# Two-layer transformer forward pass with mixed attention, memory attention and experts

A Trainium2 kernel in Tile, and a series of changes to it. Each change is traced through the code, then its result is given.

The kernel keeps 256 tokens of width 1024 in `self.h` and passes them through attention blocks, a dense feed-forward and a mixture of experts. Weights stream through `raw` tiles in a fixed plan and are split into high and low float32r halves, so that `mm3` and `project` form each product from three matmuls. `norm_x` writes two normalised `xs` tiles, calls an optional `fill()`, in which the memory projection `mem_kv` runs, and then transposes the `xs` tiles on the tensor engine. The matmuls of `mm`, the transposes of `transpose` and the table preloads of `exp_tables` go through `keep_in_program_order`, and under `tasks.run` generator tasks decide in which order the code issues them. Tile orders the rest by data dependence and by the slots of each tag: `npool` has two `xs` slots, `small` has four per tag, and `mh` and `ml` have one each.

## The inputs

The reference program's inputs, by name, type and shape:

~~~text
x: float32 [1, 256, 1024]
p: float32 [2, 1, 256, 256]
norm_mix: float32 [2, 1024]
w_in: float32 [2, 1024, 3332]
b_forget: float32 [2, 4]
lambda_q1: float32 [2, 64]
lambda_k1: float32 [2, 64]
lambda_q2: float32 [2, 64]
lambda_k2: float32 [2, 64]
diff_subln: float32 [2, 128]
ret_gn: float32 [2, 256]
w_out: float32 [2, 1024, 1024]
norm_ffn: float32 [2, 1024]
dense_w_gate: float32 [1, 1024, 2816]
dense_w_up: float32 [1, 1024, 2816]
dense_w_down: float32 [1, 2816, 1024]
router: float32 [1, 1024, 8]
moe_w_gate: float32 [1, 8, 1024, 3584]
moe_w_up: float32 [1, 8, 1024, 3584]
moe_w_down: float32 [1, 8, 3584, 1024]
ple_norm: float32 [2, 1024]
ple_gate: float32 [2, 1024, 1024]
ple_proj: float32 [2, 256, 1024]
final_norm: float32 [1024]
mem_2: float32 [1, 256, 1024]
positions_2: int32 [1, 256]
norm_g_2: float32 [2, 1024]
w_in_2: float32 [2, 1024, 5120]
w_out_2: float32 [2, 1536, 1024]
moba_q_norm_2: float32 [2, 64]
moba_k_norm_2: float32 [2, 64]
hgrn_lb_logits_2: float32 [2, 512]
hgrn_o_norm_2: float32 [2, 128]
mem_norm_g_2: float32 [2, 1024]
w_mem_kv_2: float32 [2, 1024, 1024]
mem_q_norm_2: float32 [2, 128]
mem_k_norm_2: float32 [2, 128]
~~~

## The kernel

This version passes the check below. Parts that the changes do not touch are left out, as marked.

~~~python
import math
from contextlib import ExitStack
import numpy as np
import concourse.bass as bass
import concourse.tile as tile
from concourse import mybir
from concourse.bass import ds
F32 = mybir.dt.float32
F32R = mybir.dt.float32r
BF16 = mybir.dt.bfloat16
I32 = mybir.dt.int32
U8 = mybir.dt.uint8
AF = mybir.ActivationFunctionType
ALU = mybir.AluOpType
AX = mybir.AxisListType
PSUM = bass.MemoryType.PSUM
P = 128
S = 256
D = 1024
NT = S // P
KT = D // P
DEPTH = 2
NF_DENSE = 2816 // 256
NE = 8
NF_EXP = 3584 // 256
CAP = 128
EPS = 1e-6
NEG = -1e30
PW = 2080
HW = PW // 2
RAW = 5
AHEAD = 2
MIX_W = 18
SECOND_W = 20
CAUSAL = (slice(0, P), slice(P, 3 * P))
LEVELS = (64, 32, 16, 8, 4, 2, 1)
# ... lines 37 to 86 left out
def _cols(w):
    k, c = w.shape
    return w.reshape(k // P, P, c // 256, 256).transpose(2, 1, 0, 3).reshape(c // 256, P, -1)
def _rows(w):
    f, c = w.shape
    return w.reshape(f // 256, 2, P, c).transpose(0, 2, 1, 3).reshape(f // 256, P, -1)
W_IN_PARTS = {"qa": (0, 2), "ka": (512, 2), "va": (1024, 2), "qb": (1536, 1), "kb": (1792, 1),
# ... lines 94 to 96 left out
def _layout(inp):
# ... lines 98 to 100 left out
    o["pT"] = a["p"].reshape(DEPTH, S, 2, P).transpose(0, 3, 2, 1).reshape(DEPTH, P, 2 * S)
    o["memT"] = a["mem_2"].reshape(S, KT, P).transpose(2, 1, 0).reshape(P, KT * S)
    o["mem"] = a["mem_2"].reshape(NT, P, D).transpose(1, 0, 2).reshape(P, NT * D)
    o["pos"] = a["positions_2"].reshape(NT, P).transpose(1, 0)
    for k in ("norm_mix", "norm_ffn", "ple_norm", "final_norm", "b_forget", "lambda_q1", "lambda_k1",
              "lambda_q2", "lambda_k2", "diff_subln", "ret_gn", "norm_g_2", "moba_q_norm_2",
              "moba_k_norm_2", "hgrn_o_norm_2"):
        o[k] = a[k]
    o["mem_gT"] = a["mem_norm_g_2"].reshape(DEPTH, KT, P).transpose(0, 2, 1)
    o["lbT"] = a["hgrn_lb_logits_2"].reshape(DEPTH, 4, P).transpose(2, 0, 1).reshape(P, DEPTH * 4)
    o["mqT"] = a["mem_q_norm_2"].transpose(1, 0)
# ... lines 112 to 115 left out
    for n, (c0, k) in W_IN_PARTS.items():
        o["w_" + n] = np.stack([_cols(w[i][:, c0:c0 + 256 * k]) for i in range(DEPTH)])
    o["w_vf"] = w[:, :, 2048:2308].reshape(DEPTH, KT, P, 260).transpose(0, 2, 1, 3).reshape(DEPTH, P, -1)
    w = a["w_in_2"]
    for n, (c0, k) in W_IN2_PARTS.items():
# ... lines 121 to 128 left out
    o["d_down"] = _rows(a["dense_w_down"][0])
    o["router"] = a["router"][0].reshape(KT, P, NE).transpose(1, 0, 2).reshape(P, KT * NE)
    o["e_gate"] = np.stack([_cols(a["moe_w_gate"][0, e]) for e in range(NE)])
    o["e_up"] = np.stack([_cols(a["moe_w_up"][0, e]) for e in range(NE)])
    o["e_down"] = np.stack([_rows(a["moe_w_down"][0, e]) for e in range(NE)])
    return {k: np.ascontiguousarray(v) for k, v in o.items()}
class Weights:
    def __init__(self, nc, raw_pool, split_pool):
        self.nc, self.raw_pool, self.split_pool = nc, raw_pool, split_pool
        self.plan, self.raw, self.halves = [], {}, {}
        self.pos = self.sent = self.done = 0
    def add(self, key, ap, split=True):
        self.plan.append((key, ap, split))
    def pump(self, upto):
        while self.sent < min(upto, len(self.plan)):
            ap = self.plan[self.sent][1]
            raw = self.raw_pool.tile([P, PW], F32, tag="raw", name=f"raw_{self.sent}")
            self.nc.sync.dma_start(raw[:, : ap.shape[1]], ap)
            self.raw[self.sent] = raw
            self.sent += 1
    def split_upto(self, half):
        while self.done <= half and self.done // 2 < len(self.plan):
# ... lines 151 to 153 left out
            if split:
                n = ap.shape[1] // 2
                raw = self.raw[i][:, k * n:(k + 1) * n]
                wh = self.split_pool.tile([P, HW], F32R, tag="wh", name=f"wh_{i}_{k}")
                wl = self.split_pool.tile([P, HW], F32R, tag="wl", name=f"wl_{i}_{k}")
# ... lines 159 to 164 left out
    def next(self, key):
        want, ap, split = self.plan[self.pos]
        assert want == key, (want, key)
        self.pos += 1
        return self.pos - 1, ap.shape[1], split
    def take_raw(self, key):
        i, n, split = self.next(key)
        assert not split
        self.split_upto(2 * i + 1)
        return self.raw.pop(i)[:, :n]
    def take(self, key, k):
        i, _, split = self.next(key)
        assert split
        self.split_upto(2 * i + 1 + AHEAD)
        parts = []
        for j in range(2):
            wh, wl = (t.rearrange("p (k c) -> p k c", k=k // 2) for t in self.halves.pop(2 * i + j))
            parts += [(wh[:, n, :], wl[:, n, :]) for n in range(k // 2)]
        return parts
class Done:
    def __init__(self, n=1):
        self.left, self.time = n, 0.0
    def set(self, time):
        self.left -= 1
        self.time = max(self.time, time)
class Tasks:
    def __init__(self):
        self.clock, self.active, self.free = 0.0, [], {}
    def spawn(self, gen):
        self.active.append([self.clock, gen])
    def acquire(self, what, n=1):
        while self.free[what] < n:
            yield None
        self.free[what] -= n
    def release(self, what, n=1):
        self.free[what] += n
    def need(self, done):
        while done.left > 0 or done.time > self.clock:
            yield None
    def step(self, entry):
        try:
            lat = next(entry[1])
        except StopIteration:
            return None
        if lat is None:
            return False
        entry[0] = self.clock + lat
        return True
# ... lines 213 to 236 left out
class Net:
    def __init__(self, ctx, tc, io):
        self.tc, self.nc, self.io = tc, tc.nc, io
        pool = lambda name, bufs, **kw: ctx.enter_context(tc.tile_pool(name=name, bufs=bufs, **kw))
# ... lines 241 to 244 left out
        self.xpool = pool("xpool", 1)
        self.npool = pool("npool", 2)
        self.small_pool = pool("small", 4)
        self.pmm = pool("pmm", 3, space=PSUM)
        self.pacc = pool("pacc", 3, space=PSUM)
# ... lines 250 to 253 left out
    def t(self, pool, shape, tag, dt=F32, bufs=None):
        self.uid += 1
        kw = {} if bufs is None else {"bufs": bufs}
        return pool.tile(list(shape), dt, tag=tag, name=f"{tag}_{self.uid}", **kw)
    def wt(self, *free, dt=F32):
        n = int(np.prod(free))
        a = self.t(self.work, [P, 512], "w", dt)[:, :n]
        if len(free) == 2:
            a = a.rearrange("p (a b) -> p a b", a=free[0])
        elif len(free) == 3:
            a = a.rearrange("p (a b c) -> p a b c", a=free[0], b=free[1])
        return a
    def small(self, n, tag, dt=F32):
        return self.t(self.small_pool, [P, 8], tag, dt)[:, :n]
    def mm_ps(self):
        return self.t(self.pmm, [P, 512], "mm")
    def acc_ps(self):
        return self.t(self.pacc, [P, 512], "acc")
    def at_ps(self):
        return self.t(self.pat, [P, 512], "at")
    def const(self, pool, name):
        o, n = C_OFFS[name]
        c = self.t(pool, [P, n], "c_" + name, bufs=1)
        self.nc.sync.dma_start(c, self.io["cst"][:, o:o + n])
        return c
    def row(self, pool, ap, n, tag):
        r = self.t(pool, [P, n], tag, bufs=1)
        self.nc.sync.dma_start(r, ap.partition_broadcast(P))
        return r
    def load(self, pool, ap, n, tag, dt=F32):
        r = self.t(pool, [P, n], tag, dt, bufs=1)
        self.nc.sync.dma_start(r, ap)
        return r
    def setup(self):
        nc = self.nc
        self.exp_tables()
        self.h = self.t(self.cpool, [P, NT, D], "h")
        nc.sync.dma_start(self.h[:, 0, :], self.io["x"][:P, :])
        self.ident = self.const(self.cpool, "ident")
        nc.sync.dma_start(self.h[:, 1, :], self.io["x"][P:, :])
        self.tri = self.const(self.cpool, "tri")
        self.causal = self.t(self.cpool, [P, P], "causal_bf", BF16)
        self.ident_bf = self.t(self.cpool, [P, P], "ident_bf", BF16)
        with self.tc.tile_pool(name="setup", bufs=1) as sp:
            nc.vector.tensor_copy(self.causal, self.const(sp, "causal"))
        nc.vector.tensor_copy(self.ident_bf, self.ident)
        self.eps = self.t(self.cpool, [P, 1], "eps")
        nc.vector.memset(self.eps, EPS)
        self.one = self.t(self.cpool, [P, 1], "one")
        nc.vector.memset(self.one, 1.0)
        self.km = [self.t(self.cpool, [P, 4, S], f"km{l}") for l in range(DEPTH)]
        self.vm = [self.t(self.cpool, [P, NT, 512], f"vm{l}") for l in range(DEPTH)]
        self.rmem = self.t(self.cpool, [P, NT], "rmem")
    def stage(self, name, bufs):
        ctx = ExitStack()
        self.work = ctx.enter_context(self.tc.tile_pool(name=name, bufs=bufs))
        return ctx
    def mm(self, out, lhsT, rhs, start, stop):
        self.tc.keep_in_program_order(self.nc.tensor.matmul(out, lhsT, rhs, start=start, stop=stop))
        n = int(np.prod(rhs.shape[1:]))
        per = {F32: 3.33, F32R: 0.422, BF16: 0.422}[rhs.dtype]
        self.tasks.clock += max(n * per, 53.0 if rhs.dtype == BF16 else 107.0)
    def mm3(self, out, a, b, start=True, stop=True):
        (ah, al), (bh, bl) = a, b
        self.mm(out, ah, bh, start, False)
        self.mm(out, ah, bl, False, False)
        self.mm(out, al, bh, False, stop)
    def transpose(self, out, in_):
        self.tc.keep_in_program_order(self.nc.tensor.transpose(out, in_, self.ident))
        self.tasks.clock += 213.0
    def transposes(self, blocks):
        tp = self.at_ps()
        for j, b in enumerate(blocks):
            self.transpose(tp[:, j * P:(j + 1) * P], b)
        return tp
    def exp_tables(self):
        ins = self.nc.scalar.preload_act_table_set("natural_log_exp_and_others")
        self.tc.keep_in_program_order(ins)
    def silu(self, out, src):
        self.nc.scalar.activation(out, src, AF.Silu)
        self.exp_tables()
    def rstd(self, ss, n, width):
        nc = self.nc
        ln, r = self.small(n, "ln"), self.small(n, "rstd")
        nc.scalar.activation(ln, ss, AF.Ln, bias=self.eps, scale=1.0 / width)
        nc.scalar.activation(r, ln, AF.Exp, scale=-0.5)
        return r
    def split(self, hi, lo, src, scale=None):
        nc = self.nc
        if scale is None:
            nc.scalar.activation(hi, src, AF.Copy)
            nc.vector.tensor_tensor(lo, src, hi.bitcast(F32), op=ALU.subtract)
        else:
            nc.scalar.activation(hi, src, AF.Copy, scale=scale)
            nc.vector.scalar_tensor_tensor(lo, src, scale, hi.bitcast(F32), op0=ALU.mult, op1=ALU.subtract)
    def split_tile(self, src, *free, scale=None):
        hi, lo = self.wt(*free, dt=F32R), self.wt(*free, dt=F32R)
        self.split(hi, lo, src, scale)
        return hi, lo
    def norm_gain(self, ap):
        return self.row(self.npool, ap, D, "gain")
    def rms_tok(self, src, gain):
        nc = self.nc
        ss = self.small(1, "ss")
        xs = self.t(self.npool, [P, D], "xs")
        nc.scalar.activation(xs, src, AF.Square, accum_out=ss)
        r = self.rstd(ss, 1, D)
        nc.vector.scalar_tensor_tensor(xs, src, r, gain, op0=ALU.mult, op1=ALU.mult)
        return xs
    def norm_T(self, xs, tt, xh, xl):
        for g in range(2):
            tp = self.transposes([xs[:, kt * P:(kt + 1) * P] for kt in range(4 * g, 4 * g + 4)])
            sl = (slice(None), slice(4 * g, 4 * g + 4), slice(tt * P, (tt + 1) * P))
            self.split(xh[sl], xl[sl], tp.rearrange("p (k t) -> p k t", k=4))
    def norm_x(self, gain_ap, fill=None):
        xh = self.t(self.xpool, [P, KT, S], "xh", F32R)
        xl = self.t(self.xpool, [P, KT, S], "xl", F32R)
        gain = self.norm_gain(gain_ap)
        self.exp_tables()
        xs = [self.rms_tok(self.h[:, tt, :], gain) for tt in range(NT)]
        if fill is not None:
            fill()
        for tt in range(NT):
            self.norm_T(xs[tt], tt, xh, xl)
        return xh, xl
    def project(self, out, pairs, start=True, stop=True):
        last = len(pairs) - 1
        for k, ((ah, al), (bh, bl), w) in enumerate(pairs):
            self.mm(out, ah, bh, start and k == 0, False)
            self.mm(out, *((ah, bl) if w == 0 else (al, bh)), False, False)
        for k, ((ah, al), (bh, bl), w) in enumerate(pairs):
            self.mm(out, *((al, bh) if w == 0 else (ah, bl)), False, stop and k == last)
    def fm(self, out, w, x, c):
        cs = slice(c * P, (c + 1) * P)
        self.project(out, [((wh[:, cs], wl[:, cs]), (x[0][:, k, :], x[1][:, k, :]), 0) for k, (wh, wl) in enumerate(w)])
    def tm(self, out, x, w, tt, cs=slice(None), start=True, stop=True):
        ts_ = slice(tt * P, (tt + 1) * P)
        pairs = [((x[0][:, k, ts_], x[1][:, k, ts_]), (wh[:, cs], wl[:, cs]), 1) for k, (wh, wl) in enumerate(w)]
        self.project(out, pairs, start, stop)
    def fm_piece(self, key, x):
        w = self.w.take(key, KT)
        ps = self.mm_ps().rearrange("p (c t) -> p c t", c=2)
        for c in range(2):
            self.fm(ps[:, c, :], w, x, c)
            yield 0.0
        return ps
    def tm_piece(self, key, x):
        w = self.w.take(key, KT)
        ps = self.mm_ps().rearrange("p (t c) -> p t c", t=2)
        for tt in range(NT):
            self.tm(ps[:, tt, :], x, w, tt)
            yield 0.0
        return ps
# ... lines 407 to 418 left out
    def softmax(self, scs, cols):
        nc = self.nc
        n = len(scs) * len(cols)
        nmx, sm, rs = self.small(n, "nmx"), self.small(n, "sm"), self.small(n, "rs")
        ps = []
        for j, sc in enumerate(scs):
            p = self.wt(512)
            for m, cs in enumerate(cols):
                k = j * len(cols) + m
                nc.vector.tensor_reduce(nmx[:, k:k + 1], sc[:, cs], axis=AX.X, op=ALU.max, negate=True)
                nc.scalar.activation(p[:, cs], sc[:, cs], AF.Exp, bias=nmx[:, k:k + 1], accum_out=sm[:, k:k + 1])
            ps.append(p)
        nc.vector.reciprocal(rs, sm)
        return ps, rs
    def normalise(self, ps, rs, cols):
        for j, p in enumerate(ps):
            for m, cs in enumerate(cols):
                k = j * len(cols) + m
                self.nc.vector.tensor_scalar(p[:, cs], p[:, cs], rs[:, k:k + 1], None, op0=ALU.mult)
    def causal_scores(self, q, k, j, extra=None):
        sc = self.acc_ps()
        pr = slice(64 * j, 64 * j + 64)
        for tt, cs in enumerate(CAUSAL):
            nk = (tt + 1) * P
            self.mm3(sc[:, cs], [a[pr, tt * P:nk] for a in q], [a[pr, :nk] for a in k], True, False)
            if extra is not None:
                extra(sc[:, cs], pr, nk)
            self.mm(sc[:, cs.stop - P:cs.stop], self.ident_bf, self.causal, False, True)
        return sc
    def causal_values(self, out, v, pT):
        f = lambda a, b0, b1: a[:, b0:b1, :].rearrange("p b q -> p (b q)")
        self.mm3(out, [a[:, 0, :] for a in v], [f(a, 0, 2) for a in pT], True, False)
        self.mm3(out[:, P:], [a[:, 1, :] for a in v], [f(a, 2, 3) for a in pT], False, True)
# ... lines 452 to 469 left out
    def plan_mix(self, i):
        io, add = self.io, self.w.add
        col = lambda n, g=0: add(f"{n}{g}", io["w_" + n][i, g])
        out = lambda g: add(f"out{g}", io["w_out"][i, g])
        for g in range(2):
            col("qa", g), col("ka", g), col("va", g)
        add("vf0", io["w_vf"][i])
        col("qb"), col("kb"), out(0)
        col("qc"), col("kc"), col("vc"), out(1)
        col("gc"), out(2), out(3)
    def plan_mem_x(self):
        self.w.add("mem", self.io["mem"], False)
        self.w.add("memT0", self.io["memT"], False)
    def plan_kv(self, layer, j):
        self.w.add(f"kv{layer}{j}", self.io["w_mem_kv"][layer, j])
    def diff_head(self, d, q, k, va, lam, sub, y, done):
# ... lines 486 to 489 left out
        (p, p1), rs = self.softmax(scs, CAUSAL)
        lr = self.small(2, "lr")
        nc.vector.tensor_scalar(lr, rs[:, 2:4], lam, None, op0=ALU.mult)
        for tt, cs in enumerate(CAUSAL):
# ... lines 494 to 505 left out
        self.mm3(ops[:, P:S], pb(2), vb(1), False, True)
        o, ss = self.wt(NT, P), self.small(NT, "ss")
        for tt in range(NT):
            nc.scalar.activation(o[:, tt, :], ops[:, tt * P:(tt + 1) * P], AF.Square, accum_out=ss[:, tt:tt + 1])
        r = self.rstd(ss, NT, P)
        for tt in range(NT):
            nc.vector.scalar_tensor_tensor(o[:, tt, :], ops[:, tt * P:(tt + 1) * P], r[:, tt:tt + 1], sub,
# ... lines 513 to 517 left out
    def fox_decay(self, i, z):
# ... lines 519 to 522 left out
        nc.vector.scalar_tensor_tensor(a, z, -1.0, z, op0=ALU.mult, op1=ALU.max)
        nc.scalar.activation(a, a, AF.Exp, scale=-1.0)
        nc.scalar.activation(a, a, AF.Ln, bias=self.one)
        for c0 in range(0, P, 32):
            nc.vector.scalar_tensor_tensor(lf[:, :, c0:c0 + 4], z, 0.0, a, op0=ALU.min, op1=ALU.subtract)
# ... lines 528 to 550 left out
    def pair_T(self, a):
        tp = self.transposes([a[:, tt, c * P:(c + 1) * P] for c in range(2) for tt in range(NT)])
        return self.split_tile(tp.rearrange("p (c t) -> p c t", c=2), 2, S)
    def retention(self, qr, kr, vc, gam, gate, y, done):
# ... lines 555 to 584 left out
        bc = lambda a: a.unsqueeze(2).to_broadcast([P, 8, 64])
        mu, var = self.small(8, "mu"), self.small(8, "var")
        nc.vector.tensor_reduce(mu, o, axis=AX.X, op=ALU.add)
        nc.vector.tensor_scalar(mu, mu, 1.0 / 64, None, op0=ALU.mult)
        oc, sq = self.wt(8, 64), self.wt(8, 64)
        nc.vector.tensor_tensor(oc, o, bc(mu), op=ALU.subtract)
        nc.scalar.activation(sq, oc, AF.Square)
        nc.vector.tensor_reduce(var, sq, axis=AX.X, op=ALU.add)
        r = self.rstd(var, 8, 64)
        nc.vector.tensor_tensor(oc, oc, bc(r), op=ALU.mult)
        yield from tasks.need(gate[1])
# ... lines 596 to 601 left out
    def lam(self, i):
        nc, pool = self.nc, self.work
        lam_init = 0.8 - 0.6 * math.exp(-0.3 * i)
        e = self.small(2, "lam")
        for k in range(2):
            q = self.row(pool, self.io[f"lambda_q{k + 1}"][i], 64, f"lq{k}")
            kk = self.row(pool, self.io[f"lambda_k{k + 1}"][i], 64, f"lk{k}")
            nc.vector.scalar_tensor_tensor(q, q, 1.0, kk, op0=ALU.mult, op1=ALU.mult, accum_out=e[:, k:k + 1])
        nc.scalar.activation(e, e, AF.Exp)
        neg = self.t(pool, [P, 1], "nlam", bufs=1)
        nc.vector.tensor_tensor(neg, e[:, 1:2], e[:, 0:1], op=ALU.subtract)
# ... lines 613 to 616 left out
    def mix_stream(self, i, x):
# ... lines 618 to 631 left out
        for g in range(2):
            q = self.split_tile((yield from self.fm_piece(f"qa{g}", x)), 2, S, scale=0.125)
            k = self.split_tile((yield from self.fm_piece(f"ka{g}", x)), 2, S)
            va = self.split_tile((yield from self.tm_piece(f"va{g}", x)), NT, 256)
            ys.append(new_y())
            dones.append(Done(2))
            for d in range(2):
                tasks.spawn(self.diff_head(d, [a[:, d, :] for a in q], [a[:, d, :] for a in k],
                                           [a[:, :, d * P:(d + 1) * P] for a in va], lam, sub, ys[g], dones[g]))
        w = self.w.take("vf0", KT)
        vh, vl = self.wt(NT, 256, dt=F32R), self.wt(NT, 256, dt=F32R)
        z = self.t(pool, [P, NT, 4], "fz", bufs=1)
# ... lines 644 to 650 left out
        def decay():
            cum[0] = yield from self.fox_decay(i, z)
            cum[1].set(tasks.clock)
        tasks.spawn(decay())
        q = self.split_tile((yield from self.fm_piece("qb0", x)), 2, S, scale=0.125)
        k = self.split_tile((yield from self.fm_piece("kb0", x)), 2, S)
        ys.append(new_y())
        dones.append(Done(2))
        for c in range(2):
            def pair(c=c, y=ys[2], done=dones[2]):
                yield from tasks.need(cum[1])
                def extra(out, pr, nk):
                    h = 2 * c + pr.start // 64
                    self.mm(out, nsel[pr, h, :], cum[0][pr, :nk], False, False)
                def finish(out):
                    for j in range(2):
                        pr = slice(64 * j, 64 * j + 64)
                        self.split(y[0][pr, c, :], y[1][pr, c, :], out[pr, S * j:S * j + S])
                    done.set(tasks.clock + 1500.0)
                yield from self.causal_pair([a[:, c, :] for a in q], [a[:, c, :] for a in k],
                                            [a[:, :, c * P:(c + 1) * P] for a in (vh, vl)], extra, finish)
            tasks.spawn(pair())
        yield from tasks.need(dones[0])
        yield from self.add_rows([("out0", ys[0])])
        qr = self.rotated((yield from self.tm_piece("qc0", x)), rc, rsn)
        kr = self.rotated((yield from self.tm_piece("kc0", x)), rc, rsn)
        vc = self.wt(NT, 256)
        nc.scalar.activation(vc, (yield from self.tm_piece("vc0", x)), AF.Copy)
        ys.append(new_y())
        dones.append(Done())
        gate = [None, Done()]
        tasks.spawn(self.retention(qr, kr, vc, gam, gate, ys[3], dones[3]))
        yield from tasks.need(dones[1])
        yield from self.add_rows([("out1", ys[1])])
        gate[0] = self.wt(NT, 256)
        self.silu(gate[0], (yield from self.tm_piece("gc0", x)))
        nc.gpsimd.tensor_tensor(gate[0], gate[0], gn.unsqueeze(1).to_broadcast([P, NT, 256]), op=ALU.mult)
        gate[1].set(tasks.clock + 2500.0)
        yield from tasks.need(dones[2])
        yield from tasks.need(dones[3])
        yield from self.add_rows([("out2", ys[2]), ("out3", ys[3])])
    def mix(self, i, fill=None):
        x = self.norm_x(self.io["norm_mix"][i], fill)
        with self.stage(f"mix{i}", MIX_W):
            self.tasks.run(self.mix_stream(i, x))
    def plan_kv(self, layer, pieces):
        if layer == 0 and 0 in pieces:
            self.w.add("mem", self.io["mem"], False)
        if 0 in pieces:
            self.w.add(f"memT{layer}", self.io["memT"], False)
        for j in pieces:
            self.w.add(f"kv{layer}{j}", self.io["w_mem_kv"][layer, j])
    def mem_kv(self, layer, pieces):
        nc, tasks = self.nc, self.tasks
        if 0 in pieces:
            self.mx = [self.t(self.mpool, [P, KT, S], f"m{n}", F32R, bufs=1) for n in "hl"]
        if layer == 0 and 0 in pieces:
            mem = self.w.take_raw("mem").rearrange("p (t d) -> p t d", t=NT)
            ss = self.small(NT, "ssm")
            for tt in range(NT):
                junk = self.mx[tt].rearrange("p k t -> p (k t)")[:, :D]
                nc.scalar.activation(junk, mem[:, tt, :], AF.Square, accum_out=ss[:, tt:tt + 1])
            nc.vector.tensor_copy(self.rmem, self.rstd(ss, NT, D))
        if 0 in pieces:
            g = self.load(self.mpool, self.io["mem_gT"][layer], KT, f"mem_gT{layer}")
            self.gk = self.load(self.mpool, self.io["mkT"], DEPTH, f"mkT{layer}")
            raw = self.w.take_raw(f"memT{layer}").rearrange("p (k t) -> p k t", k=KT)
            nc.vector.tensor_tensor(raw, raw, g.unsqueeze(2).to_broadcast([P, KT, S]), op=ALU.mult)
            self.split(*self.mx, raw)
        for j in pieces:
            ps = yield from self.tm_piece(f"kv{layer}{j}", self.mx)
            r = lambda tt: self.rmem[:, tt:tt + 1]
            if j >= 2:
                for tt in range(NT):
                    nc.scalar.activation(self.vm[layer][:, tt, 256 * j - 512:256 * j - 256], ps[:, tt, :], AF.Copy, scale=r(tt))
                continue
            k = self.t(self.mpool, [P, NT, 2, P], "mk", bufs=1)
            for tt in range(NT):
                nc.scalar.activation(k[:, tt], ps[:, tt, :].rearrange("p (h d) -> p h d", h=2), AF.Copy, scale=r(tt))
            def finish(j=j, k=k):
                x = self.head_norm(k.rearrange("p t h d -> p (t h) d"), self.mpool, "mkn")
                yield 3000.0
                tp = self.transposes([x[:, 2 * tt + c, :] for c in range(2) for tt in range(NT)])
                nc.vector.tensor_scalar(self.km[layer][:, 2 * j:2 * j + 2, :], tp.rearrange("p (c t) -> p c t", c=2),
                                        self.gk[:, layer:layer + 1], None, op0=ALU.mult)
            tasks.spawn(finish())
    def head_norm(self, src, pool=None, tag="w"):
        nc = self.nc
        n, d = src.shape[1:]
        pool = pool or self.work
        sq, xn = (self.t(pool, [P, 512], t_).rearrange("p (n d) -> p n d", n=n) for t_ in (tag, tag if tag == "w" else tag + "2"))
        ss = self.small(n, "hss")
        nc.scalar.activation(sq, src, AF.Square)
        nc.vector.tensor_reduce(ss, sq, axis=AX.X, op=ALU.add)
        r = self.rstd(ss, n, d)
        nc.vector.tensor_tensor(xn, src, r.unsqueeze(2).to_broadcast([P, n, d]), op=ALU.mult)
        return xn
    def plan_ffn(self):
        for j in range(NF_DENSE + 1):
            if j < NF_DENSE:
                self.w.add(f"g{j}", self.io["d_gate"][j])
                self.w.add(f"u{j}", self.io["d_up"][j])
            if j > 0:
                self.w.add(f"d{j - 1}", self.io["d_down"][j - 1])
    def ffn(self, fill=None):
        nc = self.nc
        x = self.norm_x(self.io["norm_ffn"][0], fill)
        with self.stage("ffn", 10):
            self.tasks.run(self.ffn_stream(x))
    def ffn_stream(self, x):
        nc = self.nc
        acc = [[self.acc_ps(), self.acc_ps()], [self.acc_ps(), self.at_ps()]]
        prev = None
        for j in range(NF_DENSE + 1):
            if j < NF_DENSE:
                gp = yield from self.fm_piece(f"g{j}", x)
                up = yield from self.fm_piece(f"u{j}", x)
            if prev is not None:
                w = self.w.take(f"d{j - 1}", 2)
                for tt in range(NT):
                    for c in range(2):
                        cs = slice(512 * c, 512 * c + 512)
                        self.tm(acc[tt][c], prev, w, tt, cs, j == 1, j == NF_DENSE)
            if j < NF_DENSE:
                sg = self.wt(2, S)
                nc.scalar.activation(sg, gp, AF.Silu)
                nc.vector.tensor_tensor(sg, sg, up, op=ALU.mult)
                prev = self.split_tile(sg, 2, S)
        for tt in range(NT):
# ... lines 780 to 782 left out
    def plan_ple_proj(self, i):
        self.w.add(f"ple_proj{i}", self.io["ple_proj"][i, 0])
    def plan_ple(self, i):
        for j in range(4):
            self.w.add(f"ple{j}", self.io["ple_gate"][i, j])
    def ple_stream(self, i, x, pp):
        nc = self.nc
        for j in range(4):
            ps = yield from self.tm_piece(f"ple{j}", x)
            cs = slice(256 * j, 256 * j + 256)
            sg = self.wt(NT, 256)
            nc.scalar.activation(sg, ps, AF.Sigmoid)
            nc.vector.tensor_tensor(sg, sg, pp[:, :, cs], op=ALU.mult)
            nc.vector.tensor_tensor(self.h[:, :, cs], self.h[:, :, cs], sg, op=ALU.add)
# ... lines 797 to 815 left out
    def final(self):
        nc = self.nc
        gain = self.norm_gain(self.io["final_norm"])
        self.exp_tables()
        for tt in range(NT):
            xs = self.rms_tok(self.h[:, tt, :], gain)
            nc.scalar.activation(self.h[:, tt, :], xs, AF.Copy)
    def plan_moe(self):
        last = None
        for e in range(NE):
            for c in range(NF_EXP):
                self.w.add(f"eg{e}_{c}", self.io["e_gate"][e, c])
                self.w.add(f"eu{e}_{c}", self.io["e_up"][e, c])
                if last is not None:
                    self.w.add("ed%d_%d" % last, self.io["e_down"][last])
                last = (e, c)
        self.w.add("ed%d_%d" % last, self.io["e_down"][last])
    def route(self, xs, rw, low, stri, ones):
        nc, pool = self.nc, self.work
        lg = self.t(pool, [P, NT, NE], "lg", bufs=1)
# ... lines 836 to 838 left out
        for tt in range(NT):
            ps = self.mm_ps()
            xTs = []
            for g in range(2):
                tp = self.transposes([xs[tt][:, kt * P:(kt + 1) * P] for kt in range(4 * g, 4 * g + 4)])
                xT = self.wt(4, P)
                nc.scalar.activation(xT, tp.rearrange("p (k t) -> p k t", k=4), AF.Copy)
                xTs.append(xT)
            for kt in range(KT):
                self.mm(ps[:, :NE], xTs[kt // 4][:, kt % 4, :], rw[:, kt * NE:(kt + 1) * NE], kt == 0, kt == KT - 1)
            nc.vector.tensor_copy(lg[:, tt, :], ps[:, :NE])
            oth = lg[:, tt:tt + 1, :].to_broadcast(sh)
# ... lines 851 to 866 left out
        nc.vector.tensor_scalar(slot, slot, -1.0, None, op0=ALU.add)
        nmx, sm, rs = self.small(NT, "nmx"), self.small(NT, "sm"), self.small(NT, "rs")
        nc.vector.tensor_reduce(nmx, lg, axis=AX.X, op=ALU.max, negate=True)
        gates = self.t(pool, [P, NT, NE], "gates", bufs=1)
        for tt in range(NT):
            nc.scalar.activation(gates[:, tt, :], lg[:, tt, :], AF.Exp, bias=nmx[:, tt:tt + 1])
        nc.vector.tensor_tensor(gates, gates, sel, op=ALU.mult)
        nc.vector.tensor_reduce(sm, gates, axis=AX.X, op=ALU.add)
# ... lines 875 to 881 left out
    def one_hot(self, slot, iota, e):
        pe = self.wt(NT, P, dt=F32R)
        for tt in range(NT):
            self.nc.vector.tensor_scalar(pe[:, tt, :], iota, slot[:, tt, e:e + 1], None, op0=ALU.is_equal)
        return pe
# ... lines 887 to 897 left out
    def expert_inputs(self, xn, pe, e):
        nc = self.nc
        both = self.t(self.xpool, [P, KT, S], "xh" if e % 2 == 0 else "xl", F32R)
        x = (both[:, :, :P], both[:, :, P:])
        for half in range(2):
# ... lines 903 to 909 left out
    def moe(self, fill=None):
        nc = self.nc
        with self.stage("moe", 14):
            pool = self.work
            gain = self.norm_gain(self.io["norm_ffn"][1])
            rw = self.load(pool, self.io["router"], KT * NE, "rw")
            low, stri, iota = (self.const(pool, n) for n in ("low", "stri", "iota"))
            ones = self.t(pool, [P, P], "ones", bufs=1)
            nc.vector.memset(ones, 1.0)
            self.w.split_upto(2 * self.w.pos)
            self.exp_tables()
            xs = [self.rms_tok(self.h[:, tt, :], gain) for tt in range(NT)]
            if fill is not None:
                fill()
            gates, slot, most = self.route(xs, rw, low, stri, ones)
            xn = [self.t(pool, [P, NT, D], n, F32R, bufs=1) for n in ("xnh", "xnl")]
            for tt in range(NT):
                self.split(xn[0][:, tt, :], xn[1][:, tt, :], xs[tt])
            for _ in self.expert_inputs(xn, self.one_hot(slot, iota, 0), 0):
                pass
# ... lines 930 to 932 left out
    def expert_loop(self, xn, gates, slot, iota):
        nc = self.nc
        last = scatter = inputs = None
        for n in range(NE * NF_EXP + 1):
            e, c = divmod(n, NF_EXP)
            if e < NE:
                if c == 0:
                    x, pT = self.expert
                gu = self.mm_ps().rearrange("p (a f) -> p a f", a=2)
                self.tm(gu[:, 0, :], x, self.w.take(f"eg{e}_{c}", KT), 0)
                self.tm(gu[:, 1, :], x, self.w.take(f"eu{e}_{c}", KT), 0)
                sg = self.wt(256)
                nc.scalar.activation(sg, gu[:, 0, :], AF.Silu)
# ... lines 946 to 968 left out
    def scatter(self, e, pT, ys, gates):
        for n, (yh, yl) in enumerate(ys):
            cs = slice(512 * n, 512 * n + 512)
            for tt in range(NT):
                ps = self.mm_ps()
                ts_ = slice(tt * P, (tt + 1) * P)
                self.mm(ps, pT[:, ts_], yh, True, False)
                self.mm(ps, pT[:, ts_], yl, False, True)
                self.nc.vector.scalar_tensor_tensor(self.h[:, tt, cs], ps, gates[:, tt, e:e + 1], self.h[:, tt, cs],
                                                    op0=ALU.mult, op1=ALU.add)
    def overflow(self, xn, gates, slot, iota, most):
        nc, tc, io = self.nc, self.tc, self.io
        n = nc.values_load(most[0:1, 0:1], min_val=0, max_val=S)
        with tc.If(n > CAP), tc.tile_pool(name="over", bufs=1) as pool:
# ... lines 983 to 989 left out
            with tc.For_i(0, NE, 1) as e:
                pe = self.one_hot(rest, iota, 0)
                xT = self.t(pool, [P, KT, P], "xT")
                for kt in range(KT):
                    ps = self.mm_ps()
                    for k in range(4):
# ... lines 996 to 999 left out
                for c in range(NF_EXP):
                    raw = self.t(pool, [P, 2048], "oraw")
                    gu = self.mm_ps().rearrange("p (a f) -> p a f", a=2)
                    for a, k in enumerate(("e_gate", "e_up")):
                        nc.sync.dma_start(raw, io[k][ds(e, 1), c].rearrange("o p c -> p (o c)"))
                        for kt in range(KT):
                            mm(gu[:, a, :], xT[:, kt, :], raw[:, kt * 256:(kt + 1) * 256], start=kt == 0, stop=kt == KT - 1)
                    sg = self.wt(256)
                    nc.scalar.activation(sg, gu[:, 0, :], AF.Silu)
# ... lines 1009 to 1048 left out
    def rope_tables(self):
        nc = self.nc
        with self.tc.tile_pool(name="rope", bufs=1) as pool:
# ... lines 1052 to 1075 left out
            nc.scalar.activation(self.rsin, ang, AF.Sin)
            nc.scalar.activation(self.rcos, ang, AF.Sin, scale=0.5)
            nc.vector.tensor_tensor(self.rcos, self.rcos, self.rcos, op=ALU.mult)
            nc.vector.tensor_scalar(self.rcos, self.rcos, -2.0, 1.0, op0=ALU.mult, op1=ALU.add)
    def rope_gains(self, l, name, gT, scale):
        nc, pool = self.nc, self.work
        g = self.row(pool, self.io[name][l], 64, "g_" + name)
# ... lines 1083 to 1092 left out
        for p0 in (0, 64):
            nc.vector.memset(col[p0:p0 + 16, :], 1.0)
        if scale != 1.0:
            nc.vector.tensor_scalar(col, col, scale, None, op0=ALU.mult)
        return a, b, col[:, l:l + 1]
    def moba_norm(self, ps, tables):
# ... lines 1099 to 1111 left out
    def gained_T(self, a, col):
        nc = self.nc
        tp = self.transposes([a[:, tt, c * P:(c + 1) * P] for c in range(2) for tt in range(NT)])
        tp = tp.rearrange("p (c t) -> p c t", c=2)
        hi, lo = self.wt(2, S, dt=F32R), self.wt(2, S, dt=F32R)
        nc.scalar.activation(hi, tp, AF.Copy, scale=col)
        nc.vector.scalar_tensor_tensor(lo, tp, col, hi.bitcast(F32), op0=ALU.mult, op1=ALU.subtract)
        return hi, lo
    def gate_into(self, y, ops, zs, sl):
        t_ = self.wt(512)
        n = int(np.prod(ops.shape[1:]))
        t_ = t_[sl[0], :n]
        if len(ops.shape) == 3:
            t_ = t_.rearrange("p (a b) -> p a b", a=ops.shape[1])
        self.nc.vector.tensor_tensor(t_, ops, zs[sl], op=ALU.mult)
        self.split(y[0][sl], y[1][sl], t_)
# ... lines 1128 to 1133 left out
            def finish(out, c=c):
                for j in range(2):
                    pr = slice(64 * j, 64 * j + 64)
                    self.gate_into(y, out[pr, S * j:S * j + S], zs[0], (pr, c))
                done.set(tasks.clock + 2500.0)
            def pair(c=c, finish=finish):
                yield from self.causal_pair([a[:, c, :] for a in qT], [a[:, c, :] for a in kT],
                                            [a[:, :, c * P:(c + 1) * P] for a in v], None, finish)
            tasks.spawn(pair())
    def hgrn_bounds(self):
        nc, pool = self.nc, self.work
        lg = self.load(pool, self.io["lbT"], 8, "lbT")
        m, e, sm, rs = (self.small(4, f"lb{k}") for k in range(4))
        d = self.t(pool, [P, 2, 4], "lbd", bufs=1)
        nc.vector.tensor_tensor(m, lg[:, 0:4], lg[:, 4:8], op=ALU.max)
        for k in range(2):
            nc.vector.tensor_tensor(d[:, k, :], lg[:, 4 * k:4 * k + 4], m, op=ALU.subtract)
        nc.scalar.activation(d, d, AF.Exp)
        nc.vector.tensor_tensor(sm, d[:, 0, :], d[:, 1, :], op=ALU.add)
        nc.vector.reciprocal(rs, sm)
# ... lines 1154 to 1163 left out
        nc.vector.tensor_scalar(one, one, 1e-18, None, op0=ALU.max)
        nc.scalar.activation(one, one, AF.Ln)
        nc.vector.tensor_tensor(lb[:, 0:2, :], one, none, op=ALU.add)
        return lb
    def hgrn_gates(self, l, g, fps, lb):
# ... lines 1169 to 1171 left out
        nc.vector.scalar_tensor_tensor(a, f, -1.0, f, op0=ALU.mult, op1=ALU.max)
        nc.scalar.activation(a, a, AF.Exp, scale=-1.0)
        nc.scalar.activation(a, a, AF.Ln, bias=self.one)
        nc.vector.scalar_tensor_tensor(lf, f, 0.0, a, op0=ALU.min, op1=ALU.subtract)
        nc.vector.scalar_tensor_tensor(kf, f, 0.0, a, op0=ALU.max, op1=ALU.add)
        nc.scalar.activation(kf, kf, AF.Exp, scale=-1.0)
        if l > 0:
            mn = f
# ... lines 1180 to 1185 left out
            nc.vector.tensor_tensor(mn, mn, lf, op=ALU.subtract)
            nc.scalar.activation(mn, mn, AF.Exp)
            nc.scalar.activation(mn, mn, AF.Ln, bias=self.one)
            nc.vector.tensor_tensor(lf, lf, mn, op=ALU.add)
        return lf, kf
    def hgrn_head(self, c, lfs, kf, q, v, lv, msk, on, zs, y, done):
# ... lines 1192 to 1196 left out
        for tt in range(NT):
            lh, ll = (b[:, tt, c * P:(c + 1) * P] for b in lfs[0])
            for half in range(2):
# ... lines 1200 to 1207 left out
                nc.scalar.activation(et[:, tt, 4 * half:4 * half + 4, :],
                                     ep.rearrange("p (n t) -> p n t", n=4), AF.Exp)
                yield 0.0
        tasks.release("acc")
# ... lines 1212 to 1246 left out
        self.mm(op[:, P:2 * P], sT[:, 1, :], v[0][:, 1, dv], False, True)
        o, ss = self.wt(NT, P), self.small(NT, "ss")
        for tt in range(NT):
            nc.scalar.activation(o[:, tt, :], op[:, tt * P:(tt + 1) * P], AF.Square, accum_out=ss[:, tt:tt + 1])
        r = self.rstd(ss, NT, P)
        for tt in range(NT):
            nc.vector.scalar_tensor_tensor(o[:, tt, :], op[:, tt * P:(tt + 1) * P], r[:, tt:tt + 1], on,
# ... lines 1254 to 1313 left out
        def silu_z(g, zs):
            zs[0] = self.wt(2, S)
            self.silu(zs[0], (yield from self.fm_piece(f"z{g}", x)))
            zs[1].set(tasks.clock + 2500.0)
# ... lines 1318 to 1320 left out
            def to_tokens(lf=lf, lfs=lfs):
                yield 6000.0
                tp = self.transposes([lf[:, c, tt * P:(tt + 1) * P] for tt in range(NT) for c in range(2)])
                lfs[0] = self.split_tile(tp.rearrange("p (t d) -> p t d", t=NT), NT, 256)
                lfs[1].set(tasks.clock + 1500.0)
# ... lines 1326 to 1358 left out
    def block2(self, l):
        x = self.norm_x(self.io["norm_g_2"][l])
        with self.stage(f"second{l}", SECOND_W):
            self.tasks.run(self.block2_stream(l, x))
    def store(self, out):
        for tt in range(NT):
            self.nc.sync.dma_start(out[tt * P:(tt + 1) * P, :], self.h[:, tt, :])
# ... lines 1366 to 1380 left out
    def run(self, out):
# ... lines 1382 to 1384 left out
        with self.tc.tile_pool(name="memory", bufs=1) as self.mpool:
# ... lines 1386 to 1397 left out
_ORDER = (
# ... lines 1399 to 1404 left out
def kernel(**inputs):
# ... lines 1406 to 1409 left out
    io = {
        k: nc.dram_tensor("in_" + k, v.shape, mybir.dt.from_np(v.dtype), kind="ExternalInput").ap()
        for k, v in arrays.items()
    }
    out = nc.dram_tensor("out_x", (S, D), F32, kind="ExternalOutput").ap()
# ... lines 1415 to 1419 left out
~~~

## The check

Each version is built for the chip and then run in the instruction-level simulator with its race detector on. The run must end, and the outputs must be finite and agree with the reference within bounds. A version can fail by a data race (a PSUM bank conflict among them), a semaphore race, a deadlock, NaN or inf, wrong values, a read of memory that it has not written, or a refusal by the build. The simulator fills memory that was never written with NaN and refuses most reads of bytes that still belong to an earlier tile. Tile gives a tile its slot at its first write; tiles of one tag take their slots in the order in which the code first writes them, while other ready work may be reordered; a deadlock over slots is found when the kernel is built.

## Change 1, to the kernel above

~~~diff
--- before.py
+++ after.py
@@ -708,7 +708,7 @@
             mem = self.w.take_raw("mem").rearrange("p (t d) -> p t d", t=NT)
             ss = self.small(NT, "ssm")
             for tt in range(NT):
-                junk = self.mx[tt].rearrange("p k t -> p (k t)")[:, :D]
+                junk = self.t(self.npool, [P, D], "xs")
                 nc.scalar.activation(junk, mem[:, tt, :], AF.Square, accum_out=ss[:, tt:tt + 1])
             nc.vector.tensor_copy(self.rmem, self.rstd(ss, NT, D))
         if 0 in pieces:
@@ -716,6 +716,7 @@
             self.gk = self.load(self.mpool, self.io["mkT"], DEPTH, f"mkT{layer}")
             raw = self.w.take_raw(f"memT{layer}").rearrange("p (k t) -> p k t", k=KT)
             nc.vector.tensor_tensor(raw, raw, g.unsqueeze(2).to_broadcast([P, KT, S]), op=ALU.mult)
+            self.mx = [self.t(self.mpool, [P, KT, S], f"m{n}", F32R, bufs=1) for n in "hl"]
             self.split(*self.mx, raw)
         for j in pieces:
             ps = yield from self.tm_piece(f"kv{layer}{j}", self.mx)
~~~

The change writes the squares of `mem` into `xs` tiles of `npool` instead of `self.mx`, and allocates `self.mx` a second time just before `self.split(*self.mx, raw)`. Two things are to be checked: whether each `junk` can get an `xs` slot without waiting on work that the code places after it, and whether the earlier `self.mx` pair leaves the single `mh` and `ml` slots available to the second.

`norm_x` writes two `xs` tiles through `rms_tok`, then calls `fill()`, the hook in which `mem_kv` runs, and reads them only afterwards in `self.norm_T(xs[tt], tt, xh, xl)`. The pool is `pool("npool", 2)`, so these two tiles hold both `xs` slots. The `junk` of `tt` = 0 is a third tile, and its slot comes only from the transposes in `norm_T`.

Those transposes use `keep_in_program_order`, so they stand behind the tensor work of `mem_kv`. With `0 in pieces`, piece 0 runs and its `finish` transposes `x`. That `x` comes from `k`, `k` was scaled by `r(tt)` from `self.rmem`, and `self.rmem` needs `ss`, the `accum_out` of the Square into `junk`. Square waits for a slot, the slot for `norm_T`, `norm_T` for `finish`, and `finish` for Square.

The first `self.mx` pair is now never written. A tile takes its slot at its first write, so `mh` and `ml` are open to the second pair. The circle over `xs` remains, and the build cannot order it.

Verdict: it deadlocks.

Result: the version deadlocked.

~~~text
DeadlockException: Deadlock detected!
Tile xs_238_1772 (needed by I-1773, InstActivation from kernel.py::712) is waiting for a slot of tag 'xs' of pool 'npool' (bufs=2); all of that tag's slots are held by xs_228_1754, xs_232_1762.
Tile gain_360_4217 (needed by I-4218, InstDMACopy from kernel.py::281) is waiting for a slot of tag 'gain' of pool 'npool' (bufs=1); all of that tag's slots are held by gain_328_3753.
Tile wh_23_1_2058 (needed by I-2060, InstActivation from kernel.py::159) is waiting for a slot of tag 'wh' of pool 'split' (bufs=5); all of that tag's slots are held by wh_21_0_1866, wh_21_1_1870, wh_22_0_1995, wh_22_1_1999, wh_23_0_2054.
[cut]
~~~

## Change 2, to the kernel above

~~~diff
--- before.py
+++ after.py
@@ -334,9 +334,13 @@
         self.exp_tables()
     def rstd(self, ss, n, width):
         nc = self.nc
-        ln, r = self.small(n, "ln"), self.small(n, "rstd")
-        nc.scalar.activation(ln, ss, AF.Ln, bias=self.eps, scale=1.0 / width)
-        nc.scalar.activation(r, ln, AF.Exp, scale=-0.5)
+        v, r, u = (self.small(n, k) for k in ("var", "rstd", "rstd2"))
+        nc.scalar.activation(r, ss, AF.Ln, bias=self.eps, scale=1.0 / width)
+        nc.scalar.activation(r, r, AF.Exp, scale=-0.5)
+        nc.vector.tensor_scalar(v, ss, -0.5 / width, -0.5 * EPS, op0=ALU.mult, op1=ALU.add)
+        nc.vector.tensor_tensor(u, r, r, op=ALU.mult)
+        nc.vector.tensor_tensor(u, u, v, op=ALU.mult)
+        nc.vector.scalar_tensor_tensor(r, u, 1.5, r, op0=ALU.add, op1=ALU.mult)
         return r
     def split(self, hi, lo, src, scale=None):
         nc = self.nc
@@ -716,6 +720,7 @@
             self.gk = self.load(self.mpool, self.io["mkT"], DEPTH, f"mkT{layer}")
             raw = self.w.take_raw(f"memT{layer}").rearrange("p (k t) -> p k t", k=KT)
             nc.vector.tensor_tensor(raw, raw, g.unsqueeze(2).to_broadcast([P, KT, S]), op=ALU.mult)
+            self.mx = [self.t(self.mpool, [P, KT, S], f"m{n}", F32R, bufs=1) for n in "hl"]
             self.split(*self.mx, raw)
         for j in pieces:
             ps = yield from self.tm_piece(f"kv{layer}{j}", self.mx)
~~~

The change adds a refinement step on the vector engine to `rstd`, with tiles `var` and `rstd2`, and allocates `self.mx` again before `self.split(*self.mx, raw)`. Two things are to be checked: whether the first `self.mx` pair, which holds `junk`, gives up its single slots before the second pair is written, and whether `v` can get a `var` slot while `retention` holds its own `var` as `ss`.

In layer 0 the Square of `tt` = 0 writes a view of `mh` and that of `tt` = 1 a view of `ml`. No instruction reads `junk`; only `ss` goes on, to `rstd`. Each first tile therefore has one accessor, placed before `self.split(*self.mx, raw)` and needing only `mem`. Once both Squares end, the single `mh` and `ml` slots pass to the second pair. In layer 1 the first pair is never written and takes no slot.

`small_pool` is `pool("small", 4)`, four slots per tag. `retention` writes its `var` by `tensor_reduce` and passes it as `ss`; `rstd` then writes `v`, the second `var` tile, while the first is still read. Two of four slots suffice, and the last reads of both lie inside `rstd`, so neither waits on later code.

The arithmetic holds as well. With x = `ss`/`width` + `EPS`, `v` is -0.5x, `u` becomes -0.5x·r², and the last line gives (`u` + 1.5)·r, the Newton step for 1/sqrt(x).

Verdict: it passes the check.

Result: the version passed the check.

## Change 3, to the kernel above

~~~diff
--- before.py
+++ after.py
@@ -708,7 +708,7 @@
             mem = self.w.take_raw("mem").rearrange("p (t d) -> p t d", t=NT)
             ss = self.small(NT, "ssm")
             for tt in range(NT):
-                junk = self.mx[tt].rearrange("p k t -> p (k t)")[:, :D]
+                junk = self.t(self.npool, [P, D], "xs")
                 nc.scalar.activation(junk, mem[:, tt, :], AF.Square, accum_out=ss[:, tt:tt + 1])
             nc.vector.tensor_copy(self.rmem, self.rstd(ss, NT, D))
         if 0 in pieces:
~~~

The change writes the squares of `mem` in `mem_kv` into `xs` tiles of `npool` instead of views of `self.mx`. Two things are to be checked: whether `self.mx`, now first written by `self.split(*self.mx, raw)`, gets its single slots at that point in each layer, and whether each `junk` can get one of the `xs` slots without waiting on work that the code places after it.

`self.mx` is still allocated under `if 0 in pieces:` with `bufs=1`, but its first write is now in `self.split(*self.mx, raw)`. In layer 0 no earlier tile has held `mh` or `ml`, so both slots are free there. In layer 1 the slots come free after the `tm_piece` matmuls of layer 0, which the code places earlier. This place holds.

`rms_tok` takes an `xs` tile for each of the two `tt` in `norm_x`, and `npool` has two buffers. `fill()`, where `mem_kv` runs, comes next, and the readers of the two tiles, the transposes of `norm_T`, come after it. The first `junk` finds zero free slots.

The release cannot come. `keep_in_program_order` puts the `norm_T` transposes behind those of `finish` for piece 0. These need `head_norm` of `k`, `k` needs `self.rmem` as its scale, `self.rmem` needs `rstd(ss, NT, D)`, and `ss` is accumulated by the very Square that waits to write `junk`. The circle is closed, so the build finds a deadlock.

Verdict: it deadlocks.

Result: the version deadlocked.

~~~text
DeadlockException: Deadlock detected!
Tile xs_238_1772 (needed by I-1773, InstActivation from kernel.py::712) is waiting for a slot of tag 'xs' of pool 'npool' (bufs=2); all of that tag's slots are held by xs_228_1754, xs_232_1762.
Tile gain_358_4215 (needed by I-4216, InstDMACopy from kernel.py::281) is waiting for a slot of tag 'gain' of pool 'npool' (bufs=1); all of that tag's slots are held by gain_326_3751.
Tile wh_23_1_2056 (needed by I-2058, InstActivation from kernel.py::159) is waiting for a slot of tag 'wh' of pool 'split' (bufs=5); all of that tag's slots are held by wh_21_0_1864, wh_21_1_1868, wh_22_0_1993, wh_22_1_1997, wh_23_0_2052.
[cut]
~~~

## Change 4, on top of change 2

~~~diff
--- before.py
+++ after.py
@@ -720,7 +720,6 @@
             self.gk = self.load(self.mpool, self.io["mkT"], DEPTH, f"mkT{layer}")
             raw = self.w.take_raw(f"memT{layer}").rearrange("p (k t) -> p k t", k=KT)
             nc.vector.tensor_tensor(raw, raw, g.unsqueeze(2).to_broadcast([P, KT, S]), op=ALU.mult)
-            self.mx = [self.t(self.mpool, [P, KT, S], f"m{n}", F32R, bufs=1) for n in "hl"]
             self.split(*self.mx, raw)
         for j in pieces:
             ps = yield from self.tm_piece(f"kv{layer}{j}", self.mx)
~~~

The change removes the second allocation of `self.mx`, so that `junk` and `self.split(*self.mx, raw)` write the same pair of tiles in layer 0. Two things are to be checked: whether the split replaces every element of `junk` that `tm_piece` later reads from `self.mx`, and whether the pair of layer 0 has had its last read by the time layer 1 needs the `mh` and `ml` slots.

Each `self.mx` tile has `KT` × `S` = 8 × 256 = 2048 elements per partition, and `junk` covers the first `D` = 1024 of `mh` or of `ml`. `split` then writes `hi` by a scalar-engine copy and `lo` by a vector-engine subtract, both over the full `[P, KT, S]`. Tile tracks write after write on the same tile, so the subtract into `ml` waits for the Square that wrote there. `tm_piece` reads all 8 values of `k` and both 128-token halves, and every one of those 2048 elements comes from the split.

In layer 1 a call with `0 in pieces` allocates a new pair, first written by its own split. The pair of layer 0 is read by the kv matmuls that the code has issued through `tm_piece`; once `self.mx` is reassigned, `mem_kv` passes only the new pair on. The slots of `mh` and `ml` thus wait on the layer 0 split and these matmuls, all placed earlier by the code. They need nothing from the layer 1 split, so the wait ends.

Verdict: it passes the check.

Result: the version passed the check.
